# A change to a kernel

A Trainium2 kernel in Tile. Each change is traced through the code before it is run; then its result is given, and at the end why.

## The inputs

From the reference program:

~~~python
D_MODEL = 1024
BATCH = 1
SEQ = 512
DEPTH = 1
CHUNK = 64
N_PREV_CHUNKS = 8
BAND = (N_PREV_CHUNKS + 1) * CHUNK
HEAD_DIM = 64
H_A = 8
H_B = 4
V_DIM_B = 2 * HEAD_DIM
W_A = H_A * HEAD_DIM
QK_B = H_B * 2 * HEAD_DIM
W_B = H_B * V_DIM_B
REL_CLIP = 128
N_REL = 2 * REL_CLIP + 1
ROT_DIM = HEAD_DIM // 4
ROPE_THETA = 500000.0
D_FF = 4 * D_MODEL
Q_BLOCK = 128
LN_EPS = 1e-5
RMS_EPS = 1e-5
NEG_INF = -1e30
DEEPNORM_ALPHA = (2.0 * DEPTH) ** 0.25
DEEPNORM_BETA = (8.0 * DEPTH) ** -0.25
N_GATES = 2
IN_COLS = 3 * W_A + 2 * QK_B + W_B + N_GATES * D_MODEL
GDN_HEADS = 4
GDN_HEAD_DIM = 128
GDN_WIDTH = GDN_HEADS * GDN_HEAD_DIM
GDN_CONV = 4
GDN_CHUNK = 64
DIL_HEADS = 8
DIL_HEAD_DIM = 64
DIL_WIDTH = DIL_HEADS * DIL_HEAD_DIM
DIL_PATTERNS = ((128, 1), (512, 4), (2048, 16))
BAND_BLOCK = 128
MIX_WIDTH = GDN_WIDTH + DIL_WIDTH
IN_COLS_2 = 3 * GDN_WIDTH + GDN_WIDTH + 2 * GDN_HEADS + 3 * DIL_WIDTH
D_FF_2 = 2816
FFN_CONV = 3
EPS = 1e-6
_drawn_inputs = setup_inputs
def setup_inputs(seed=0):
    out = dict(first_inputs(seed))
    for name, value in second_inputs(seed + 1).items():
        if name != "x":
            out[name + "_2"] = value
    return out
def setup_inputs(seed=0):
    import zlib
    import numpy as np
    out = dict(_drawn_inputs(seed))
    spreads = {}
    factors = {'b_gate': 5.35,
     'rel_bias': 2.824,
     'lambda_q1': 64.0,
     'lambda_q2': 3.346,
     'lambda_k2': 5.142,
     'subln_g': 3.553,
     'norm1_w_2': 3.73,
     'gdn_norm_w_2': 6.157,
     'norm2_w_2': 10.81,
     'final_norm_w_2': 8.017}
    for name, (base, spread) in spreads.items():
        noise = np.random.default_rng([zlib.crc32(name.encode()), seed]).standard_normal(out[name].shape)
        drawn = base * np.exp(spread * noise) if base else spread * noise
        out[name] = __import__('jax').numpy.asarray(drawn.astype(out[name].dtype))
    for name, factor in factors.items():
        out[name] = (out[name] * factor).astype(out[name].dtype)
    return out
~~~

## The kernel

This version passes the check below. Parts that the changes do not touch are left out, as marked.

~~~python
import math
from contextlib import ExitStack
import numpy as np
import concourse.bass as bass
import concourse.tile as tile
from concourse import mybir
F32 = mybir.dt.float32
F32R = mybir.dt.float32r
I32 = mybir.dt.int32
AF = mybir.ActivationFunctionType
ALU = mybir.AluOpType
AX = mybir.AxisListType
PSUM = bass.MemoryType.PSUM
P = 128
S = 512
D = 1024
ALPHA = 2.0 ** 0.25
BIG = 1.0e30
C_BG = 0
C_SUB = C_BG + 16
C_ROT = C_SUB + 1
C_CQ = C_ROT + 4
C_CF = C_CQ + 12 * 4
C_GN = C_CF + 44 * 3
N_COLS = C_GN + 1
N_MASKS = 2 * P + 2 + 64 + 2 * P
LIMIT = {"T": 4, "PT": 2, "ra": 3, "rb": 1, "sc": 2, "tr": 2, "pv": 1}
KN = {'p0': 12, 'q0': 48, 'p1': 56, 'q1': 60, 'p2': 120, 'q2': 150, 'p3': 156, 'q3': 160, 'ahead': 3, 'pu': 1.6, 'du': 1.4, 'tr': 1.8, 'gs': 1.5, 'gp': 1.3, 'so': 1.0, 'gf': 1.0, 'ch': 1.3, 'gg': 1.0, 'up': 1.0, 'cv': 1.0, 'ln': 1.0, 'gn': 1.0, 'ro': 1.6, 'a_gap': 6.4, 'd_gap': 5.5, 'l_gap': 4.6, 'p_gap': 4.5, 's_gap': 2.0, 'f_gap': 2.5, 'wlo': 1.2}
class Order:
    def __init__(self):
        self.clock, self.tasks, self.held, self.queues = 0.0, [], {}, {}
    def spawn(self, gen, wait=0.0):
        task = [self.clock + wait, gen]
        self.tasks.append(task)
        return task
    def defer(self, wait, fn):
        def one():
            fn()
            return
            yield
        return self.spawn(one(), wait)
    def step(self, task):
        try:
            task[0] = self.clock + next(task[1])
        except StopIteration:
            self.tasks.remove(task)
    def did(self):
        for task in list(self.tasks):
            if task in self.tasks and task[0] <= self.clock:
                self.step(task)
    def first(self):
        task = min(self.tasks, key=lambda x: x[0])
        self.clock = max(self.clock, task[0])
        if self.clock > 5000:
            raise RuntimeError(f"{self.held} {self.queues} " + str([g.gi_frame.f_locals.get("i") for _, g in self.tasks]) + str([(g.gi_code.co_name, g.gi_frame.f_lineno) for _, g in self.tasks]))
        self.step(task)
    def finish(self, tasks):
        while any(task in self.tasks for task in tasks):
            self.first()
    def ends(self, tasks):
        while any(task in self.tasks for task in tasks):
            yield 0.2
    def force(self, task):
        while task in self.tasks:
            self.step(task)
    def drain(self):
        while self.tasks:
            self.first()
    def lease(self, tag, n=1, urgent=False):
        queue, me = self.queues.setdefault(tag, []), object()
        queue.insert(0 if urgent else len(queue), me)
        while queue[0] is not me or self.held.get(tag, 0) + n > LIMIT[tag]:
            yield 0.1
        queue.pop(0)
        self.held[tag] = self.held.get(tag, 0) + n
    def grab(self, tag):
        while self.held.get(tag, 0) + 1 > LIMIT[tag]:
            self.first()
        self.held[tag] = self.held.get(tag, 0) + 1
    def free(self, tag, n=1):
        self.held[tag] -= n
class Halves:
    def __init__(self, tiles):
        self.tiles = tiles
    def __getitem__(self, key):
        p, k, t = key
        if isinstance(k, slice):
            return self.tiles[k.start // 4][p, k.start % 4:k.start % 4 + k.stop - k.start, t]
        return self.tiles[k // 4][p, k % 4, t]
class Weights:
    def __init__(self, tc, ctx, order, wts, raw_bufs=4, bufs=4, ahead=None):
        self.nc, self.order, self.wts, self.n = tc.nc, order, wts, wts.shape[0]
        self.raw_p = ctx.enter_context(tc.tile_pool(name="wraw", bufs=raw_bufs))
        self.hi_p = ctx.enter_context(tc.tile_pool(name="whi", bufs=bufs))
        self.lo_p = ctx.enter_context(tc.tile_pool(name="wlo", bufs=bufs))
        self.loaded = self.made = self.used = 0
        self.raw, self.parts, self.tasks = {}, {}, {}
        self.raw_bufs, self.ahead = raw_bufs, int(KN["ahead"])
    def load(self, upto):
        while self.loaded < min(upto, self.n):
            c = self.loaded
            t = self.raw_p.tile([P, 1024], F32, tag="raw", name=f"raw{c}")
            self.nc.sync.dma_start(out=t, in_=self.wts[c])
            self.raw[c] = t
            self.loaded += 1
    def make(self, upto):
        while self.made < min(upto, self.n):
            c = self.made
            self.made += 1
            self.load(c + 1)
            hi = self.hi_p.tile([P, 1024], F32R, tag="hi", name=f"whi{c}")
            lo = self.lo_p.tile([P, 1024], F32R, tag="lo", name=f"wlo{c}")
            self.parts[c] = (hi, lo)
            self.nc.scalar.copy(hi, self.raw[c])
            self.tasks[c] = self.order.defer(KN["wlo"], lambda c=c, hi=hi, lo=lo: self.rest(c, hi, lo))
    def rest(self, c, hi, lo):
        eng = self.nc.gpsimd if any(KN[f"p{i}"] <= c < KN[f"q{i}"] for i in range(4)) else self.nc.vector
        eng.tensor_tensor(lo, self.raw.pop(c), hi.bitcast(F32), ALU.subtract)
        self.load(c + 1 + self.raw_bufs)
    def take(self, n):
        c = self.used
        self.make(c + (n if n > 1 else 1 + self.ahead))
        for i in range(n):
            self.order.force(self.tasks.pop(c + i))
        self.used += n
        return [self.parts.pop(c + i) for i in range(n)]
def build(tc, A):
    with ExitStack() as ctx:
        with tc.manual_schedule():
            body(tc, ctx, A)
def body(tc, ctx, A):
    nc = tc.nc
    out = A["out"]
    order = Order()
    spawn, defer, did, finish, drain = order.spawn, order.defer, order.did, order.finish, order.drain
    lease, grab, free = order.lease, order.grab, order.free
    W = Weights(tc, ctx, order, A["wts"])
    const = ctx.enter_context(tc.tile_pool(name="const", bufs=1))
    big = ctx.enter_context(tc.tile_pool(name="big", bufs=1))
    att = ctx.enter_context(tc.tile_pool(name="att", bufs=2))
    sm = ctx.enter_context(tc.tile_pool(name="sm", bufs=4))
    ps = ctx.enter_context(tc.tile_pool(name="ps", bufs=1, space=PSUM))
    dram = ctx.enter_context(tc.tile_pool(name="dr", bufs=1, space=bass.MemoryType.DRAM))
    tt, stt, ts_ = nc.vector.tensor_tensor, nc.vector.scalar_tensor_tensor, nc.vector.tensor_scalar
    act = nc.scalar.activation
    uid = [0]
    def nm(s):
        uid[0] += 1
        return f"{s}_{uid[0]}"
    def slot(tag, shape=(P, S), dt=F32):
        return big.tile(list(shape), dt, tag=tag, name=nm(tag))
    def tmp(tag, shape=(P, S), dt=F32):
        return att.tile(list(shape), dt, tag=tag, bufs=LIMIT[tag], name=nm(tag))
    def mm():
        return ps.tile([P, S], F32, tag="mm", bufs=3, name=nm("mm"))
    def bank(tag):
        return ps.tile([P, S], F32, tag=tag, bufs=LIMIT[tag], name=nm(tag))
    def small(tag, n=1, dt=F32, bufs=4):
        return sm.tile([P, n], dt, tag=tag, bufs=bufs, name=nm(tag))
    def mmul(o, l, r, start, stop):
        n = 1
        for d in r.shape[1:]:
            n *= d
        order.clock += max(n, 128) / 2400.0 * (1 if l.dtype == F32R else 4)
        nc.tensor.matmul(o, l, r, start=start, stop=stop)
    def transposes(o, srcs):
        for j, s in enumerate(srcs):
            order.clock += 0.109
            nc.tensor.transpose(o[:, j * P:(j + 1) * P], s, ident)
    def mm3(o, l, r, first, last):
        (lh, ll), (rh, rl) = l, r
        mmul(o, lh, rh, first, False)
        mmul(o, lh, rl, False, False)
        mmul(o, ll, rh, False, last)
    def proj_f(n, X, evac, kt=8, halves=None):
        def cols_of(s, k):
            return slice((s * kt + k) * P, (s * kt + k + 1) * P)
        j = 0
        if halves:
            ws = W.take(4)
            os = [mm(), mm(), mm(), bank("pv")]
            for half in range(2):
                halves[half]()
                ts = slice(256 * half, 256 * half + 256)
                for i in range(4):
                    wh, wl = ws[i]
                    for k in range(8):
                        c = cols_of(0, k)
                        mm3(os[i][:, ts], (wh[:, c], wl[:, c]), (X[0][:, k, ts], X[1][:, k, ts]), k == 0, k == 7)
                        if k % 2:
                            did()
                    if half:
                        W.make(W.used + i + 1)
                        evac(i, os[i])
            j = 4
        while j < n:
            (wh, wl), = W.take(1)
            for s in range(8 // kt):
                o = mm()
                for k in range(kt):
                    c = cols_of(s, k)
                    mm3(o, (wh[:, c], wl[:, c]), (X[0][:, k, :], X[1][:, k, :]), k == 0, k == kt - 1)
                    did()
                evac(j, o)
                j += 1
# ... lines 206 to 224 left out
    def whole(X):
        return [(lambda k, x=x: x[:, k, :]) for x in X]
    def split(hi, lo, src):
        nc.scalar.copy(hi, src)
        tt(lo, src, hi.bitcast(F32), ALU.subtract)
    def rsqrt(v, y, t, pool=False):
        yi = y.bitcast(I32)
        ts_(yi, v.bitcast(I32), 1, None, ALU.logical_shift_right)
        ts_(yi, yi, -1.0, float(0x5F3759DF), ALU.mult, ALU.add)
        for _ in range(3):
            if pool:
                nc.gpsimd.tensor_tensor(t, y, y, ALU.mult)
                nc.gpsimd.tensor_tensor(t, t, v, ALU.mult)
                nc.gpsimd.tensor_scalar(t, t, -0.5, 1.5, ALU.mult, ALU.add)
                nc.gpsimd.tensor_tensor(y, y, t, ALU.mult)
            else:
                tt(t, y, y, ALU.mult)
                stt(t, t, -0.5, v, ALU.mult, ALU.mult)
                stt(y, t, 1.5, y, ALU.add, ALU.mult)
        return y
# ... lines 245 to 249 left out
    ident = const.tile([P, P], F32, name="ident")
    nc.sync.dma_start(out=ident, in_=A["ident"])
    cols = const.tile([P, N_COLS], F32, name="cols")
    nc.sync.dma_start(out=cols, in_=A["cols"])
    X = [slot("Xh", (P, 8, S), F32R), slot("Xl", (P, 8, S), F32R)]
# ... lines 255 to 264 left out
    hb = const.tile([P, 16], F32, name="hb")
    lamn = const.tile([P, 1], F32, name="lamn")
    sub8 = const.tile([P, 1], F32, name="sub8")
# ... lines 268 to 308 left out
    def score_max(T, sc, strip, m):
        N = T.shape[1]
        nc.vector.tensor_tensor_reduce(T, sc[:, :N], strip[:, S - N:], -1.0, 3.0e38, ALU.add, ALU.min, accum_out=m)
    def head_pair(N):
        n = 1 if N <= 256 else 2
        def heads(get):
            ts = [get() for _ in range(n)]
            return [ts[0][:, :N], ts[1][:, :N] if n == 2 else ts[0][:, N:2 * N]]
        return n, heads
    def pair_unit(i, hp, q, k, v, strips, pv, dst, may, ready):
        N = (i + 1) * P
# ... lines 320 to 329 left out
        T = heads(lambda: tmp("T"))
# ... lines 331 to 342 left out
        tr = heads(lambda: bank("tr"))
# ... lines 344 to 348 left out
        PT = heads(lambda: tmp("PT"))
# ... lines 350 to 357 left out
        while pv[i] is None or i not in ready:
# ... lines 359 to 366 left out
        if pv[i][1] == 4:
            yield KN["pu"] * (0.2)
            late = not may() and "parked" not in pv
            if late:
                pv["parked"] = True
                yield from lease("ra")
                O = tmp("ra")
# ... lines 374 to 380 left out
            free("ra" if late else "pv")
    def pair_attention(q, k, v, strips, dst, gap, may=lambda: True, ready=range(4)):
        pv, units = {}, []
        for i in range(4):
            for hp in range(4):
                units.append(spawn(pair_unit(i, hp, q, k, v, strips, pv, dst, may, ready)))
                yield gap
        yield from order.ends(units)
# ... lines 389 to 400 left out
    OA = [slot("E0", (P, 4, S), F32R), slot("E1", (P, 4, S), F32R)]
# ... lines 402 to 405 left out
    perm = list(range(8, 16)) + list(range(8)) + list(range(16, 32))
    def rope(dst, scale):
        def evac(j, o):
            grab("ra")
            a = tmp("ra")
            act(a, o, AF.Copy, scale=scale)
            def rest():
                yield KN["ro"] * (0.8)
                d = dst[:, j, :]
                b = tmp("rb")
                nc.vector.stream_shuffle(b, a, perm)
                tt(d, a, ropeC, ALU.mult)
                free("ra")
                tt(b, b, ropeS, ALU.mult)
                tt(d, d, b, ALU.add)
# ... lines 421 to 427 left out
    def gate(n):
        def evac(j, o):
            j += n
            g = gt[j // 4][:, j % 4, :]
            act(g, o, AF.Tanh, bias=hb[:, j:j + 1], scale=0.5)
            gates[j] = g
        return evac
    OB = []
    def diff_unit(i, h, pv, keep):
        N = (i + 1) * P
# ... lines 438 to 450 left out
        T = heads(lambda: tmp("T"))
# ... lines 452 to 463 left out
        tr = bank("tr")
# ... lines 465 to 468 left out
        PT = tmp("PT")
# ... lines 470 to 489 left out
        O = tmp("ra")
# ... lines 491 to 502 left out
        tr = bank("tr")
# ... lines 504 to 508 left out
        act(hi, tr3, AF.Copy, scale=sub8)
# ... lines 510 to 512 left out
    def diff_attention(gap):
        pv, keep = {}, {}
        yield from order.ends([attn_a])
        maskb = slot("R")
        keep["mask"] = maskb
        nc.vector.memset(maskb, 0.0)
        nc.vector.memset(maskb[0:64, 448:512], -BIG)
        OB.extend(slot(n, (P, 4, S), F32R) for n in ("H2", "E2"))
        for i in range(4):
            for h in range(4):
                spawn(diff_unit(i, h, pv, keep))
                yield gap
# ... lines 525 to 535 left out
    M = [lambda k, m=m: m[k // 4][:, k % 4, :] for m in Mt]
    def merge(j, o):
        g = gates[8 + j]
        stt(g, g, 1.0, o, ALU.add, ALU.mult)
        tt(g, g, gates[j], ALU.add)
        def rest():
            yield 1.4
            act(M[0](j), g, AF.Copy, scale=0.5)
            yield 0.6
            stt(M[1](j), g, 0.5, M[0](j).bitcast(F32), ALU.mult, ALU.subtract)
        merged.append(spawn(rest()))
    merged = []
    proj_f(8, OB, merge, kt=4)
    finish(merged)
    def rows(tag, *names):
        t = slot(tag, (P, len(names), D))
        for i, n in enumerate(names):
            nc.gpsimd.dma_start(out=t[:, i, :], in_=A[n].to_broadcast([P, D]))
        return [t[:, i, :] for i in range(len(names))]
    epss = const.tile([P, 2], F32, name="epss")
    nc.vector.memset(epss[:, 0:1], 1e-5)
    nc.vector.memset(epss[:, 1:2], 1e-6)
    def inv_root(v, scale, eps, res):
        m, q, r, t = (small(f"ir{i}", bufs=3) for i in range(4))
        ts_(m, v, scale, 1e-5 if eps == 0 else 1e-6, ALU.mult, ALU.add)
        act(q, v, AF.Sqrt, bias=epss[:, eps:eps + 1], scale=scale)
        yield KN["ln"] * (0.3)
        nc.vector.reciprocal(r, q)
        ts_(t, r, r, m, ALU.mult, ALU.mult)
        ts_(t, t, -0.5, 1.5, ALU.mult, ALU.add)
        tt(res, t, r, ALU.mult)
    def layer_norm(y, g, b, st):
        mv, r = small("mv", 2, bufs=3), small("lnr", bufs=3)
        nc.vector.bn_aggr(mv, st)
        yield KN["ln"] * (0.2)
        yield from inv_root(mv[:, 1:2], 1.0, 0, r)
        for c in range(2):
            c = slice(c * S, (c + 1) * S)
            stt(y[:, c], y[:, c], mv[:, 0:1], g[:, c], ALU.subtract, ALU.mult)
            stt(y[:, c], y[:, c], r, b[:, c], ALU.mult, ALU.add)
    def rms(y, o, w):
        ss, r = small("rss", bufs=3), small("rsr", bufs=3)
        act(o, y, AF.Square, accum_out=ss)
        yield KN["ln"] * (1.0)
        yield from inv_root(ss, 1.0 / D, 1, r)
        for c in range(2):
            c = slice(c * S, (c + 1) * S)
            stt(o[:, c], y[:, c], r, w[:, c], ALU.mult, ALU.mult)
    def to_f(y, dst, t):
        ts = slice(t * P, (t + 1) * P)
        for c in range(2):
            yield from lease("sc")
            tr = bank("sc")
            transposes(tr, [y[:, (4 * c + j) * P:(4 * c + j + 1) * P] for j in range(4)])
            split(dst[0][:, 4 * c:4 * c + 4, ts], dst[1][:, 4 * c:4 * c + 4, ts], tr.rearrange("p (j t) -> p j t", j=4))
            free("sc")
    def add_scaled(dst, scale, then=None):
        def evac(g, t, o):
            d = dst[:, t, g * S:(g + 1) * S]
            stt(d, d, scale, o, ALU.mult, ALU.add)
            if then:
                then(g, t)
        return evac
    def each_tile(steps, X, st=None):
        items = {}
        def then(g, t):
            if st:
                nc.vector.bn_stats(st[t][:, 6 * g:6 * g + 6], xt[:, t, g * S:(g + 1) * S])
            if g == 1:
                items[t] = spawn(steps(t, X), 1.4)
        return then, [lambda: finish([items[0], items[1]]), lambda: finish([items[2], items[3]])]
    g1, b1 = rows("E1", "ln1_g", "ln1_b")
    st = [small(f"bn{t}", 12, bufs=1) for t in range(4)]
    X = [slot("Xh", (P, 8, S), F32R), slot("Xl", (P, 8, S), F32R)]
    def ln1(t, X):
        yield from layer_norm(xt[:, t, :], g1, b1, st[t])
        yield KN["ln"] * (2.6)
        yield from to_f(xt[:, t, :], X, t)
    then, halves = each_tile(ln1, X, st)
    for g in range(2):
        proj_t([(g, range(8))], M, add_scaled(xt, ALPHA, then))
    hid, grp, todo = {}, [None], []
    hf = [lambda k, a=a: hid[k][a] for a in range(2)]
    def hidden(k, n):
        if n % 4 == 0:
            grp[0] = [slot(f"H{n // 4 + 4 * a}", (P, 4, S), F32R) for a in range(2)]
        hid[k] = [g[:, n % 4, :] for g in grp[0]]
        return hid[k]
    def ff1(half):
        def evac(j, o):
            grab("ra")
            r = tmp("ra")
            act(r, o, AF.Relu)
            hi, lo = hidden(j + 16 * half, j)
            def rest():
                yield 0.8
                yield from lease("T")
                q = tmp("T")
                tt(q, r, r, ALU.mult)
                free("ra")
                yield 0.8
                nc.scalar.copy(hi, q)
                yield 0.8
                tt(lo, q, hi.bitcast(F32), ALU.subtract)
                free("T")
            todo.append(spawn(rest()))
        return evac
    proj_f(16, X, ff1(0), halves=halves)
    finish(todo)
    for g in range(2):
        proj_t([(g, range(0, 8))], hf, add_scaled(xt, ALPHA))
        proj_t([(g, range(8, 16))], hf, add_scaled(xt, 1.0))
    g2, b2 = rows("E1", "ln2_g", "ln2_b")
    w1, = rows("E2", "norm1_w_2")
    proj_f(16, X, ff1(1))
    finish(todo)
    x2 = dram.tile([P, 4, D], F32, name="x2")
    hn = slot("E0", (P, 2, D))
    X = [slot("Xh", (P, 8, S), F32R), slot("Xl", (P, 8, S), F32R)]
    st = [small(f"bn{t}", 12, bufs=1) for t in range(4)]
    def ln2(t, X):
        yield from layer_norm(xt[:, t, :], g2, b2, st[t])
        yield KN["ln"] * (2.3)
        nc.sync.dma_start(out=x2[:, t, :], in_=xt[:, t, :])
        yield from rms(xt[:, t, :], hn[:, t % 2, :], w1)
        yield KN["ln"] * (1.6)
        yield from to_f(hn[:, t % 2, :], X, t)
    then, halves = each_tile(ln2, X, st)
    proj_t([(0, range(16, 24))], hf, add_scaled(xt, 1.0))
    proj_t([(0, range(24, 32))], hf, add_scaled(xt, 1.0, then))
    proj_t([(1, range(16, 24))], hf, add_scaled(xt, 1.0))
    proj_t([(1, range(24, 32))], hf, add_scaled(xt, 1.0, then))
    def conv(o, c, taps, y):
        act(y, o, AF.Copy, scale=cols[:, c + taps - 1:c + taps])
        yield KN["cv"] * (0.7)
        for d in range(1, taps):
            w = cols[:, c + taps - 1 - d:c + taps - d]
            stt(y[:, d:], o[:, :S - d], w, y[:, d:], ALU.mult, ALU.add)
    misc, fixed = {}, [0]
    def second_inputs():
        m = slot("R", (P, 4 * D))
        at = 0
        for n, w in (("z", 4 * S), ("state", S), ("strip", S), ("cst", N_MASKS), ("fixed", 4 * D)):
            misc[n] = m[:, at:min(at + w, 4 * D)]
            at += w
    def keep(w):
        fixed[0] += w
        return misc["fixed"][:, fixed[0] - w:fixed[0]]
    halfs = [slice(0, 64), slice(64, 128)]
    G = {}
    def to_rows(j, o):
# ... lines 687 to 691 left out
        s = tmp("ra")
        act(s, y, AF.Tanh)
        yield KN["tr"] * (0.7)
        stt(y, s, 1.0, y, ALU.add, ALU.mult)
        free("ra")
        yield KN["tr"] * (0.9)
        yield from lease("tr")
        tr = bank("tr")
        transposes(tr, [y[:, t * P:(t + 1) * P] for t in range(4)])
        free("T")
        yield KN["tr"] * (0.2)
        dst, h = G["qkv"][j // 4], j % 4
        nc.vector.tensor_copy(dst[:, :, h, :], tr.rearrange("p (t d) -> p t d", t=4))
        free("tr")
        if j < 8:
            yield KN["tr"] * (0.8)
            for t in range(4):
                n = (j // 4) * 16 + t * 4 + h
                act(tmp("rb")[:, :P], dst[:, t, h, :], AF.Square, accum_out=ssq[:, n:n + 1])
        if j == 7:
            spawn(gdn_pairs(), 1.0)
    def qkv_a(j, o):
        if j == 0:
            second_loads()
        rows_done.append(spawn(to_rows(j, o)))
        if j == 3:
            spawn(gdn_scalars())
    def rep_t(v):
        return v.rearrange("p (o d) -> p o d", o=1).to_broadcast([P, 4, 64])
    def bc(v, h, n):
        return v.rearrange("p (t h) -> p t h", t=4)[:, :, h].to_broadcast([P, 4, n])
    def gdn_scalars():
        def v3(t):
            return t.rearrange("p (t h) -> p t h", t=4)
        def rep_h(v):
            return v.rearrange("p (o h) -> p o h", o=1).to_broadcast([P, 4, 4])
        nc.scalar.copy(wbh, wba)
        yield KN["gs"] * (1.3)
        tt(wbl, wba, wbh.bitcast(F32), ALU.subtract)
        yield KN["gs"] * (1.3)
        yield from lease("pv")
        o = bank("pv")
        for k in range(8):
            c = slice(8 * k, 8 * k + 8)
            mm3(o[0:8, :], (wbh[:, c], wbl[:, c]), (X[0][:, k, :], X[1][:, k, :]), k == 0, k == 7)
        yield KN["gs"] * (0.2)
        nc.scalar.copy(baf, o[0:8, :])
        free("pv")
        yield KN["gs"] * (0.9)
        yield from lease("pv")
        o = bank("pv")
        for t in range(4):
            nc.tensor.transpose(o[:, t * 8:t * 8 + 8], baf[:, t * P:(t + 1) * P], ident[0:8, 0:8])
        yield KN["gs"] * (0.2)
        beta, x, ax, nea = keep(16), keep(16), keep(16), keep(4)
        ba3 = o[:, 0:32].rearrange("p (t c) -> p t c", t=4)
        ts_(v3(beta), ba3[:, :, 0:4], -1.0, 80.0, ALU.mult, ALU.min)
        tt(v3(x), ba3[:, :, 4:8], rep_h(dtb), ALU.add)
        free("pv")
        stt(ax, x, -1.0, x, ALU.mult, ALU.max)
        yield KN["gs"] * (0.7)
        act(beta, beta, AF.Exp)
        act(ax, ax, AF.Exp, scale=-1.0)
        act(nea, alog, AF.Exp)
        yield KN["gs"] * (0.8)
        z, z2, p, g = keep(16), keep(16), keep(16), keep(16)
        ts_(beta, beta, 1.0, None, ALU.add)
        nc.vector.reciprocal(beta, beta)
        ts_(z, ax, 2.0, None, ALU.add)
        nc.vector.reciprocal(z, z)
        tt(z, z, ax, ALU.mult)
        tt(z2, z, z, ALU.mult)
        ts_(p, z2, 1.0 / 17, None, ALU.mult)
        yield KN["gs"] * (1.5)
        for d in (15, 13, 11, 9, 7, 5, 3):
            stt(p, p, 1.0 / d, z2, ALU.add, ALU.mult)
        yield KN["gs"] * (1.5)
        stt(p, p, 1.0, z, ALU.add, ALU.mult)
        ts_(x, x, 0.0, None, ALU.max)
        stt(p, p, 2.0, x, ALU.mult, ALU.add)
        stt(v3(g), v3(p), -1.0, rep_h(nea), ALU.mult, ALU.mult)
        yield KN["gs"] * (1.2)
        yield from lease("pv")
        o = bank("pv")
        for i, m in enumerate((cum, ones, first, second)):
            mmul(o[:, 16 * i:16 * i + 16], m, g, True, True)
        yield KN["gs"] * (0.2)
        gc, gam, ke, ge = keep(16), keep(16), keep(16), keep(32)
        nc.vector.tensor_copy(gc, o[:, 0:16])
        tt(ke, o[:, 16:32], gc, ALU.subtract)
        yield KN["gs"] * (0.5)
        act(ge, o[:, 32:64], AF.Exp)
        free("pv")
        act(gam, gc, AF.Exp)
        act(ke, ke, AF.Exp)
        yield KN["gs"] * (0.8)
        tt(ke, ke, beta, ALU.mult)
        G.update(beta=beta, g=g, gc=gc, gam=gam, ke=ke, ge=ge)
    def gdn_pairs():
        la = slot("H3", (P, 2, 4, 4, 64))
        G.update(Lt=la[:, 0], at=la[:, 1])
        w = [slot("E0", (P, 2, 4, 256)), slot("E1", (P, 2, 4, 256))]
        G["WQ"] = [w[h // 2][:, h % 2] for h in range(4)]
        G["KQ"] = slot("E2", (P, 2, 8, 2, 64))
        ts_(ssq, ssq, 1e-6, None, ALU.add)
        r = rsqrt(ssq, keep(32), keep(32))
        ts_(r[:, 0:16], r[:, 0:16], 128.0 ** -0.5, None, ALU.mult)
        yield 2.5
        for t in range(4):
            for a, x in ((1, kT), (0, qT)):
                n = 16 * a + 4 * t
                tt(x[:, t], x[:, t], r[:, n:n + 4].to_broadcast([P, 4, P]), ALU.mult)
            yield 1.3
        for h in range(4):
            last = spawn(gdn_pair(h))
            yield KN["p_gap"]
        yield from order.ends([last])
        spawn(gdn_blocks())
    def gdn_pair(h):
        Lt, at, kq = G["Lt"][:, h], G["at"][:, h], G["KQ"][:, h % 2]
        yield from lease("tr", 2, True)
        yield from lease("sc", 1, True)
        yield from lease("T", 1, True)
        o = bank("sc")
        for t in range(4):
            n = 4 * t + h
            for r in halfs:
                mmul(o[r, t * 64:(t + 1) * 64], G["g"][r, n:n + 1].to_broadcast([64, 64]), cum[r, r], True, True)
        ok = bank("tr")
        transposes(ok, [kT[:, t, h, :] for t in range(4)])
        oq = bank("tr")
        transposes(oq, [qT[:, t, h, :] for t in range(4)])
        qd = tmp("T", (P, 4, P))
        nc.gpsimd.tensor_tensor(qd, qT[:, :, h, :], bc(G["gam"], h, P), ALU.mult)
        yield KN["gp"] * (0.2)
        tt(at, o[:, 0:256].rearrange("p (t d) -> p t d", t=4), bc(G["gc"], h, 64), ALU.subtract)
        free("sc")
        stt(at, at, 0.0, rep_t(neg), ALU.min, ALU.add)
        nc.scalar.copy(kq[:, :, 0, :], ok.rearrange("p (n d) -> p n d", n=8))
        nc.scalar.copy(kq[:, :, 1, :], oq.rearrange("p (n d) -> p n d", n=8))
        free("tr", 2)
        yield KN["gp"] * (0.9)
        act(at, at, AF.Exp)
        yield KN["gp"] * (0.4)
        nc.gpsimd.tensor_tensor(at, at, bc(G["beta"], h, 64), ALU.mult)
        yield from lease("sc", 1, True)
        o = bank("sc")
        for n in range(8):
            mmul(o[halfs[n % 2], n // 2 * P:n // 2 * P + P], kq[:, n, 0, :], kq[:, n].rearrange("p a d -> p (a d)"), True, True)
        yield KN["gp"] * (0.9)
        o4 = o.rearrange("p (t a d) -> p t a d", t=4, a=2)
        tt(Lt, o4[:, :, 0, :], at, ALU.mult)
        tt(at, o4[:, :, 1, :], at, ALU.mult)
        free("sc")
        yield KN["gp"] * (1.0)
        yield from lease("tr", 1, True)
        o = bank("tr")
        transposes(o, [qd[:, t, :] for t in range(4)])
        free("T")
        yield KN["gp"] * (0.2)
        nc.vector.tensor_copy(G["WQ"][h][:, :, 64:192], o.rearrange("p (t d) -> p t d", t=4))
        free("tr")
    ld = [dram.tile([P, 16, 16], F32, name=f"ld{i}") for i in range(3)]
    def blocks_of(x):
        x3 = x.rearrange("p h t d -> p (h t) d")
        for i in range(8):
            b = 16 * i % x3.shape[2]
            yield slice(16 * i, 16 * i + 16), x3[16 * i:16 * i + 16, :, b:b + 16]
    def level(h, s):
        nc.gpsimd.tensor_tensor(G["C"][:, h].rearrange("p t (a d) -> p t a d", a=2),
                                G["Lt"][:, h].rearrange("p t (o d) -> p t o d", o=1).to_broadcast([P, 4, 2, 64]),
                                lev[s].rearrange("p (o a d) -> p o a d", o=1, a=2).to_broadcast([P, 4, 2, 64]), ALU.mult)
    def gdn_blocks():
        yield 0.6
        G["U"], G["T"], G["C"] = U, T, _ = [slot(n, (P, 4, 4, P)) for n in ("H7", "E2", "H0")]
        for r, x in blocks_of(G["Lt"]):
            nc.sync.dma_start(out=ld[0][r].rearrange("u j i -> j u i"), in_=x)
        yield from lease("ra", 2, True)
        blk = tmp("ra", (P, 16, 16))
        nc.sync.dma_start(out=blk, in_=ld[0])
        nc.vector.memset(U, 0.0)
        nc.vector.memset(T, 0.0)
        yield 7.0
        for h in range(4):
            level(h, 0)
        yield from lease("PT", 1, True)
        tu = tmp("PT", (P, 2, 16, 16))
        tb, ub = tu[:, 0], tu[:, 1]
        m = tmp("ra", (P, 16, 16))
        nc.vector.memset(tb, 0.0)
        nc.vector.memset(tb.rearrange("p i c -> p (i c)")[:, 0:256:17], 1.0)
        ts_(blk, blk, -1.0, None, ALU.mult)
        for i in range(1, 16):
            w = m[:, 0:i, 0:i]
            tt(w, tb[:, 0:i, 0:i].rearrange("p j c -> p c j"),
               blk[:, 0:i, i].rearrange("p (o j) -> p o j", o=1).to_broadcast([P, i, i]), ALU.mult)
            nc.vector.tensor_reduce(tb[:, i, 0:i], w, AX.X, ALU.add)
            if i % 4 == 3:
                yield 0.8 + i * 0.08
        free("ra", 2)
        nc.vector.tensor_copy(ub, tb.rearrange("p i c -> p c i"))
        yield 0.5
        for i, x in enumerate((tb, ub)):
            nc.sync.dma_start(out=ld[1 + i], in_=x)
        free("PT")
        for i, y in enumerate((T, U)):
            for r, y_ in blocks_of(y):
                nc.sync.dma_start(out=y_, in_=ld[1 + i][r].rearrange("u i c -> i u c"))
        yield 7.5
        sols = []
        for h in range(4):
            sols.append(spawn(gdn_solve(h)))
            yield KN["s_gap"]
        yield from order.ends(sols)
        G["uv"] = slot("E2", (P, 4, 4, P))
        ends = []
        for h in range(4):
            ends.append(spawn(gdn_finish(h)))
            yield KN["f_gap"]
        yield from order.ends(ends)
        G["chain"] = spawn(gdn_chain())
    def gdn_solve(h):
        C, U, T = (G[n][:, h] for n in "CUT")
        def prod(lhs, rhs):
            o = bank("sc").rearrange("p (t d) -> p t d", t=4)
            for t in range(4):
                mmul(o[:, t, :], lhs[:, t, :], rhs[:, t, :], True, True)
            return o
        yield from lease("T", 1, True)
        x = tmp("T", (P, 4, P))
        for s in range(2):
            yield from lease("sc", 1, True)
            o = prod(C, T)
            if s == 0:
                level(h, 1)
            yield KN["so"] * (0.2)
            nc.scalar.copy(x, o)
            free("sc")
            yield KN["so"] * (0.8)
            yield from lease("sc", 2 - s, True)
            o = prod(x, U)
            if s == 0:
                o2 = prod(U, x)
            yield KN["so"] * (0.2)
            tt(U, U, o, ALU.subtract)
            free("sc")
            if s == 0:
                tt(T, T, o2, ALU.subtract)
                free("sc")
                yield KN["so"] * (1.3)
        free("T")
    def gdn_finish(h):
        U, WQ = G["U"], G["WQ"][h]
        yield from lease("T", 1, True)
        yield from lease("tr", 1, True)
        gk = tmp("T", (P, 4, P))
        tt(gk, kT[:, :, h, :], bc(G["gam"], h, P), ALU.mult)
        nc.gpsimd.tensor_tensor(kT[:, :, h, :], kT[:, :, h, :], bc(G["ke"], h, P), ALU.mult)
        o = bank("tr")
        for t in range(4):
            mmul(o[:, t * P:(t + 1) * P], U[:, h, t, :], vT[:, t, h, :], True, True)
        yield KN["gf"] * (0.6)
        nc.scalar.copy(G["uv"][:, :, h, :], o.rearrange("p (t d) -> p t d", t=4))
        free("tr")
        yield from lease("sc", 1, True)
        o = bank("sc").rearrange("p (t d) -> p t d", t=4)
        for t in range(4):
            mmul(o[:, t, :], gk[:, t, :], U[:, h, t, :], True, True)
        free("T")
        yield KN["gf"] * (0.2)
        nc.scalar.copy(WQ[:, :, 0:64], o[:, :, 0:64])
        nc.vector.tensor_copy(WQ[:, :, 192:256], o[:, :, 64:128])
        free("sc")
    second_inputs()
    rows_done = []
    cst = misc["cst"]
    cum, ones = cst[:, 0:P], cst[:, P:2 * P]
    first, second = (cst[:, 2 * P + i:2 * P + i + 1].to_broadcast([P, P]) for i in range(2))
    neg, *lev = (cst[:, 258 + a:258 + b] for a, b in ((0, 64), (64, 192), (192, 320)))
    dtb, alog, ssq = keep(4), keep(4), keep(32)
    qT, kT, vT = G["qkv"] = [slot(f"H{i}", (P, 4, 4, P)) for i in range(3)]
    baf = big.tile([8, S], F32, tag="H3", name="baf")
    wba = keep(64)
    wb2 = slot("H7", (P, 2, 64), F32R)
    wbh, wbl = wb2[:, 0], wb2[:, 1]
    def second_loads():
        nc.gpsimd.dma_start(out=wba, in_=A["w_ba"])
        nc.gpsimd.dma_start(out=dtb, in_=A["dt_bias_2"].to_broadcast([P, 4]))
        nc.gpsimd.dma_start(out=alog, in_=A["a_log_2"].to_broadcast([P, 4]))
        nc.gpsimd.dma_start(out=misc["cst"], in_=A["masks"])
        nc.gpsimd.dma_start(out=misc["strip"], in_=A["strip"])
    proj_f(12, X, qkv_a, halves=halves)
    qd = slot("H4", (P, 4, S))
    kd = slot("H5", (P, 4, S))
    vd = slot("H6", (P, 4, S))
    proj_f(4, X, lambda j, o: act(qd[:, j, :], o, AF.Copy, scale=0.125))
    proj_f(4, X, lambda j, o: nc.vector.tensor_copy(kd[:, j, :], o))
    def gdn_chain():
        uv, kend = G["uv"], kT
        u_all = slot("H0", (P, 4, 4, P))
        og = G["og"] = slot("H2", (P, 4, S))
        normed = []
        state = misc["state"]
        st4 = state.rearrange("p (h d) -> p h d", h=4)
        nc.vector.memset(state, 0.0)
        ge3 = G["ge"].rearrange("p (a t h) -> p a t h", a=2, t=4)
        for n in range(8):
            t, a = n // 2, n % 2
            r, ro = halfs[a], halfs[1 - a]
            u = u_all[r, t]
            yield from lease("sc", 1, True)
            o = bank("sc")
            o3 = o.rearrange("p (h d) -> p h d", h=4)
            for h in range(4):
                mmul(o3[:, h, :], G["WQ"][h][:, t, a * P:(a + 1) * P], st4[:, h, :], True, True)
            nc.gpsimd.tensor_tensor(st4, st4, ge3[:, a, t, :].to_broadcast([P, 4, P]), ALU.mult)
            yield KN["ch"] * (0.2)
            tt(u, uv[r, t], o3[r], ALU.subtract)
            nc.scalar.copy(og[ro, t, :], o[ro, :])
            free("sc")
            yield KN["ch"] * (0.8)
            if n < 7:
                yield from lease("tr", 1, True)
                s = bank("tr")
                for h in range(4):
                    mmul(s[:, h * P:(h + 1) * P], kend[r, t, h, :], u[:, h, :], True, True)
                yield KN["ch"] * (0.2)
                tt(state, state, s, ALU.add)
                free("tr")
            yield from lease("sc", 1, True)
            o = bank("sc")
            for h in range(4):
                mmul(o[ro, h * P:(h + 1) * P], G["at"][r, h, t, :], u[:, h, :], True, True)
            yield KN["ch"] * (0.4)
            tt(og[ro, t, :], og[ro, t, :], o[ro, :], ALU.add)
            free("sc")
            if a:
                normed.append(spawn(gdn_norm(t), 0.8))
        yield from order.ends(normed + z_done)
        OA.extend(slot(n, (P, 4, S), F32R) for n in ("H0", "H1"))
        gated = []
        for t in range(4):
            gated.append(spawn(gdn_gate(t)))
            yield 1.0
        yield from order.ends(gated)
    def gdn_norm(t):
        og = G["og"][:, t, :]
        ss = small("gss", 4, bufs=2)
        for h in range(4):
            act(tmp("rb")[:, :P], og[:, h * P:(h + 1) * P], AF.Square, accum_out=ss[:, h:h + 1])
        yield KN["gn"] * (1.2)
        nc.gpsimd.tensor_scalar(ss, ss, 4.0 / 128, 4e-6, ALU.mult, ALU.add)
        r = rsqrt(ss, small("sr", 4, bufs=2), small("st", 4, bufs=2), pool=True)
        o3 = og.rearrange("p (h d) -> p h d", h=4)
        nc.gpsimd.tensor_tensor(o3, o3, r.to_broadcast([P, 4, P]), ALU.mult)
    def gdn_gate(t):
        og = G["og"]
        yield from lease("tr", 1, True)
        yield from lease("ra", 1, True)
        tr = bank("tr")
        transposes(tr, [og[:, t, j * P:(j + 1) * P] for j in range(4)])
        yield KN["gg"] * (0.2)
        tr4 = tr.rearrange("p (j a t) -> p j a t", j=4, a=2)
        q = tmp("ra", (P, 4, 2, 64))
        z4 = szF.rearrange("p j (t a d) -> p j t a d", t=4, a=2)[:, :, t]
        for a in range(2):
            stt(q[:, :, a, :], tr4[:, :, 1 - a, :], cols[:, C_GN:C_GN + 1], z4[:, :, a, :], ALU.mult, ALU.mult)
        free("tr")
        yield KN["gg"] * (0.8)
        ts = slice(t * P, (t + 1) * P)
        q = q.rearrange("p j a t -> p j (a t)")
        nc.scalar.copy(OA[0][:, :, ts], q)
        yield KN["gg"] * (0.6)
        tt(OA[1][:, :, ts], q, OA[0][:, :, ts].bitcast(F32), ALU.subtract)
        free("ra")
    def silu_z(j, o):
        grab("ra")
        a = tmp("ra")
        act(a, o, AF.Tanh, scale=0.5)
        def rest():
            yield 0.7
            stt(szF[:, j, :], a, 1.0, o, ALU.add, ALU.mult)
            free("ra")
        z_done.append(spawn(rest()))
    def dilated():
        yield from pair_attention(qd, kd, vd, lambda h: misc["strip"], OB, KN["l_gap"], lambda: "z" in G, vd_done)
    z_done, OA, OB = [], [], []
    szF = misc["z"].rearrange("p (j t) -> p j t", j=4)
    vd_done = []
    def dilated_v(g, t, o):
        nc.scalar.copy(vd[:, t, :], o)
        vd_done.append(t)
        if t == 0:
            spawn(dilated())
    proj_t([(0, range(8))], whole(X), dilated_v)
    proj_f(4, X, silu_z)
    G["z"] = True
    o = slot("Xh", (P, 2, 4, S), F32R)
    OB.extend(o[:, i] for i in range(2))
    xt = slot("Xl", (P, 4, D))
    nc.sync.dma_start(out=xt, in_=x2)
    while "chain" not in G:
        order.first()
    finish([G["chain"]])
    proj_t([(g, range(4)) for g in range(2)], whole(OA), add_scaled(xt, 1.0))
    drain()
    w2, = rows("H2", "norm2_w_2")
    hn = slot("E2", (P, 2, D))
    X = [Halves([slot(n, (P, 4, S), F32R) for n in a]) for a in (("E0", "E1"), ("H3", "H7"))]
    def rms2(t, X):
        yield from rms(xt[:, t, :], hn[:, t % 2, :], w2)
        yield KN["ln"] * (1.5)
        yield from to_f(hn[:, t % 2, :], X, t)
    then, halves = each_tile(rms2, X)
    proj_t([(g, range(4)) for g in range(2)], whole(OB), add_scaled(xt, 1.0, then))
    gate_y = [None]
    def up_tile(j, o, k, parts):
        yield from lease("T")
        y = tmp("T")
        yield from conv(o, C_CF + 3 * (k + 22 * (j % 2)), 3, y)
        yield KN["up"] * (1.6)
        if j % 2 == 0:
            act(y, y, AF.Silu)
            gate_y[0] = y
            return
        hi, lo = parts
        tt(y, y, gate_y[0], ALU.mult)
        free("T")
        yield KN["up"] * (0.8)
        nc.scalar.copy(hi, y)
        yield KN["up"] * (0.7)
        tt(lo, y, hi.bitcast(F32), ALU.subtract)
        free("T")
    def up(k0):
        def evac(j, o):
            k = k0 + j // 2
            todo.append(spawn(up_tile(j, o, k, hidden(k, k - k0) if j % 2 else None)))
        return evac
    proj_f(24, X, up(0), halves=halves)
    finish(todo)
    for g in range(2):
        for k0 in (0, 6):
            proj_t([(g, range(k0, k0 + 6))], hf, add_scaled(xt, 1.0))
    w3, = rows("R", "final_norm_w_2")
    proj_f(20, X, up(12))
    finish(todo)
    y = slot("Xh", (P, 2, D))
    def final(t, X):
        yield from rms(xt[:, t, :], y[:, t % 2, :], w3)
        nc.sync.dma_start(out=out.rearrange("b (t p) d -> p (b t) d", p=P)[:, t, :], in_=y[:, t % 2, :])
    then, _ = each_tile(final, None)
# ... lines 1143 to 1146 left out
def host(inputs):
    import numpy as np
    I = {k: np.asarray(v) for k, v in inputs.items()}
    chunks = []
    def f8(w, c0, n):
        for j in range(n):
            a = w[:, c0 + j * P:c0 + (j + 1) * P].reshape(8, P, P)
            chunks.append(a.transpose(1, 0, 2).reshape(P, 1024))
    def f4(w):
        for j in range(w.shape[1] // 256):
            a = w[:, j * 256:(j + 1) * 256].reshape(4, P, 2, P)
            chunks.append(a.transpose(1, 2, 0, 3).reshape(P, 1024))
    def tt(w, c0, groups, ks):
        for g in range(groups):
            for k in list(ks)[::2]:
                a = w[k * P:(k + 2) * P, c0 + g * S:c0 + (g + 1) * S].reshape(2, P, S)
                chunks.append(a.transpose(1, 0, 2).reshape(P, 1024))
    w = I["w_in"][0]
    f8(w, 0, 4)
# ... lines 1166 to 1194 left out
    def taps(v):
        return v.reshape(v.shape[0], -1, P).transpose(2, 1, 0).reshape(P, -1)
    def per(v):
        return v.reshape(-1, P).T
# ... lines 1199 to 1212 left out
    j6, t6 = j % 64, np.arange(64)[None, :]
    masks.append(np.where(j6 <= t6, 0.0, -BIG).astype(np.float32))
    for s in (16, 32):
        masks.append(((j // (2 * s) == t // (2 * s)) & (j % (2 * s) < s) & (t % (2 * s) >= s)).astype(np.float32))
    d = 384 + j - np.arange(S)[None, :]
    rel = I["rel_bias"][0][:, np.clip(d, -128, 128) + 128]
# ... lines 1219 to 1221 left out
    A = {
# ... lines 1223 to 1238 left out
def kernel(**inputs):
# ... lines 1240 to 1245 left out
    for name, a in host(inputs).items():
        arrays[f"in_{name}_dram"] = a
        aps[name] = nc.dram_tensor(f"in_{name}_dram", a.shape, _mybir.dt.from_np(a.dtype), kind="ExternalInput").ap()
    aps["out"] = nc.dram_tensor("out_0_dram", (1, S, D), F32, kind="ExternalOutput").ap()
# ... lines 1250 to 1254 left out
~~~

## The check

Each version is built for the chip and then run in the instruction-level simulator with its race detector on. The run must end, and the outputs must be finite and agree with the reference within bounds. A version can fail by a data race, a semaphore race, a deadlock, NaN or inf, wrong values, a read of memory that it has not written, or a refusal by the build. The simulator fills memory that was never written with NaN and refuses most reads of bytes that still belong to an earlier tile. Tile gives a tile its slot at its first write; tiles of one tag take their slots in the order in which the code first writes them, while other ready work may be reordered; a deadlock over slots is found when the kernel is built.

## Change 1, to the kernel above

~~~diff
--- before.py
+++ after.py
@@ -25,7 +25,7 @@
 N_COLS = C_GN + 1
 N_MASKS = 2 * P + 2 + 64 + 2 * P
 LIMIT = {"T": 4, "PT": 2, "ra": 3, "rb": 1, "sc": 2, "tr": 2, "pv": 1}
-KN = {'p0': 12, 'q0': 48, 'p1': 56, 'q1': 60, 'p2': 120, 'q2': 150, 'p3': 156, 'q3': 160, 'ahead': 3, 'pu': 1.6, 'du': 1.4, 'tr': 1.8, 'gs': 1.5, 'gp': 1.3, 'so': 1.0, 'gf': 1.0, 'ch': 1.3, 'gg': 1.0, 'up': 1.0, 'cv': 1.0, 'ln': 1.0, 'gn': 1.0, 'ro': 1.6, 'a_gap': 6.4, 'd_gap': 5.5, 'l_gap': 4.6, 'p_gap': 4.5, 's_gap': 2.0, 'f_gap': 2.5, 'wlo': 1.2}
+KN = {'rw': 0.3, 'b1': 5.0, 'b2': 6.0, 'p0': 12, 'q0': 48, 'p1': 56, 'q1': 60, 'p2': 120, 'q2': 150, 'p3': 156, 'q3': 160, 'ahead': 3, 'pu': 1.6, 'du': 1.4, 'tr': 1.8, 'gs': 1.5, 'gp': 1.3, 'so': 1.0, 'gf': 1.0, 'ch': 1.3, 'gg': 1.0, 'up': 1.0, 'cv': 1.0, 'ln': 1.0, 'gn': 1.0, 'ro': 1.6, 'a_gap': 6.4, 'd_gap': 5.5, 'l_gap': 6, 'p_gap': 4.5, 's_gap': 2.0, 'f_gap': 2.5, 'wlo': 1.2}
 class Order:
     def __init__(self):
         self.clock, self.tasks, self.held, self.queues = 0.0, [], {}, {}
@@ -708,8 +708,8 @@
             for t in range(4):
                 n = (j // 4) * 16 + t * 4 + h
                 act(tmp("rb")[:, :P], dst[:, t, h, :], AF.Square, accum_out=ssq[:, n:n + 1])
-        if j == 7:
-            spawn(gdn_pairs(), 1.0)
+        if 4 <= j < 8:
+            spawn(gdn_pair(j - 4), 0.6)
     def qkv_a(j, o):
         if j == 0:
             second_loads()
@@ -787,27 +787,29 @@
         yield KN["gs"] * (0.8)
         tt(ke, ke, beta, ALU.mult)
         G.update(beta=beta, g=g, gc=gc, gam=gam, ke=ke, ge=ge)
-    def gdn_pairs():
+    def pair_tiles():
         la = slot("H3", (P, 2, 4, 4, 64))
         G.update(Lt=la[:, 0], at=la[:, 1])
         w = [slot("E0", (P, 2, 4, 256)), slot("E1", (P, 2, 4, 256))]
         G["WQ"] = [w[h // 2][:, h % 2] for h in range(4)]
         G["KQ"] = slot("E2", (P, 2, 8, 2, 64))
-        ts_(ssq, ssq, 1e-6, None, ALU.add)
-        r = rsqrt(ssq, keep(32), keep(32))
-        ts_(r[:, 0:16], r[:, 0:16], 128.0 ** -0.5, None, ALU.mult)
-        yield 2.5
-        for t in range(4):
-            for a, x in ((1, kT), (0, qT)):
-                n = 16 * a + 4 * t
-                tt(x[:, t], x[:, t], r[:, n:n + 4].to_broadcast([P, 4, P]), ALU.mult)
-            yield 1.3
-        for h in range(4):
-            last = spawn(gdn_pair(h))
-            yield KN["p_gap"]
-        yield from order.ends([last])
-        spawn(gdn_blocks())
+        G["U"] = slot("H7", (P, 4, 4, P))
+        nc.gpsimd.memset(G["U"], 0.0)
     def gdn_pair(h):
+        v, r, room = (keep(8) for _ in range(3))
+        s4 = ssq.rearrange("p (a t h) -> p a t h", a=2, t=4)
+        ts_(v[:, 0:4], s4[:, 0, :, h], 1e-6, 128.0, ALU.add, ALU.mult)
+        ts_(v[:, 4:8], s4[:, 1, :, h], 1e-6, None, ALU.add)
+        yield KN["gp"] * (0.4)
+        rsqrt(v, r, room, pool=True)
+        yield KN["gp"] * (2.0)
+        for x, c in ((kT, 4), (qT, 0)):
+            tt(x[:, :, h, :], x[:, :, h, :], r[:, c:c + 4].to_broadcast([P, 4, P]), ALU.mult)
+        yield KN["gp"] * (1.2)
+        while "gc" not in G or len(paired) < h - 1:
+            yield 0.2
+        if h == 0:
+            pair_tiles()
         Lt, at, kq = G["Lt"][:, h], G["at"][:, h], G["KQ"][:, h % 2]
         yield from lease("tr", 2, True)
         yield from lease("sc", 1, True)
@@ -851,6 +853,9 @@
         yield KN["gp"] * (0.2)
         nc.vector.tensor_copy(G["WQ"][h][:, :, 64:192], o.rearrange("p (t d) -> p t d", t=4))
         free("tr")
+        paired.append(h)
+        if len(paired) == 4:
+            spawn(gdn_blocks())
     ld = [dram.tile([P, 16, 16], F32, name=f"ld{i}") for i in range(3)]
     def blocks_of(x):
         x3 = x.rearrange("p h t d -> p (h t) d")
@@ -863,15 +868,15 @@
                                 lev[s].rearrange("p (o a d) -> p o a d", o=1, a=2).to_broadcast([P, 4, 2, 64]), ALU.mult)
     def gdn_blocks():
         yield 0.6
-        G["U"], G["T"], G["C"] = U, T, _ = [slot(n, (P, 4, 4, P)) for n in ("H7", "E2", "H0")]
+        U = G["U"]
+        G["T"], G["C"] = T, _ = [slot(n, (P, 4, 4, P)) for n in ("E2", "H0")]
         for r, x in blocks_of(G["Lt"]):
             nc.sync.dma_start(out=ld[0][r].rearrange("u j i -> j u i"), in_=x)
         yield from lease("ra", 2, True)
         blk = tmp("ra", (P, 16, 16))
         nc.sync.dma_start(out=blk, in_=ld[0])
-        nc.vector.memset(U, 0.0)
-        nc.vector.memset(T, 0.0)
-        yield 7.0
+        nc.gpsimd.memset(T, 0.0)
+        yield KN["b1"]
         for h in range(4):
             level(h, 0)
         yield from lease("PT", 1, True)
@@ -887,7 +892,7 @@
                blk[:, 0:i, i].rearrange("p (o j) -> p o j", o=1).to_broadcast([P, i, i]), ALU.mult)
             nc.vector.tensor_reduce(tb[:, i, 0:i], w, AX.X, ALU.add)
             if i % 4 == 3:
-                yield 0.8 + i * 0.08
+                yield KN["rw"]
         free("ra", 2)
         nc.vector.tensor_copy(ub, tb.rearrange("p i c -> p c i"))
         yield 0.5
@@ -897,7 +902,7 @@
         for i, y in enumerate((T, U)):
             for r, y_ in blocks_of(y):
                 nc.sync.dma_start(out=y_, in_=ld[1 + i][r].rearrange("u i c -> i u c"))
-        yield 7.5
+        yield KN["b2"]
         sols = []
         for h in range(4):
             sols.append(spawn(gdn_solve(h)))
@@ -963,7 +968,7 @@
         nc.vector.tensor_copy(WQ[:, :, 192:256], o[:, :, 64:128])
         free("sc")
     second_inputs()
-    rows_done = []
+    rows_done, paired = [], []
     cst = misc["cst"]
     cum, ones = cst[:, 0:P], cst[:, P:2 * P]
     first, second = (cst[:, 2 * P + i:2 * P + i + 1].to_broadcast([P, P]) for i in range(2))
@@ -980,12 +985,6 @@
         nc.gpsimd.dma_start(out=alog, in_=A["a_log_2"].to_broadcast([P, 4]))
         nc.gpsimd.dma_start(out=misc["cst"], in_=A["masks"])
         nc.gpsimd.dma_start(out=misc["strip"], in_=A["strip"])
-    proj_f(12, X, qkv_a, halves=halves)
-    qd = slot("H4", (P, 4, S))
-    kd = slot("H5", (P, 4, S))
-    vd = slot("H6", (P, 4, S))
-    proj_f(4, X, lambda j, o: act(qd[:, j, :], o, AF.Copy, scale=0.125))
-    proj_f(4, X, lambda j, o: nc.vector.tensor_copy(kd[:, j, :], o))
     def gdn_chain():
         uv, kend = G["uv"], kT
         u_all = slot("H0", (P, 4, 4, P))
@@ -1073,10 +1072,16 @@
             stt(szF[:, j, :], a, 1.0, o, ALU.add, ALU.mult)
             free("ra")
         z_done.append(spawn(rest()))
+    z_done, OA, OB = [], [], []
+    szF = misc["z"].rearrange("p (j t) -> p j t", j=4)
+    proj_f(12, X, qkv_a, halves=halves)
+    qd = slot("H4", (P, 4, S))
+    kd = slot("H5", (P, 4, S))
+    vd = slot("H6", (P, 4, S))
+    proj_f(4, X, lambda j, o: act(qd[:, j, :], o, AF.Copy, scale=0.125))
+    proj_f(4, X, lambda j, o: nc.scalar.copy(kd[:, j, :], o))
     def dilated():
         yield from pair_attention(qd, kd, vd, lambda h: misc["strip"], OB, KN["l_gap"], lambda: "z" in G, vd_done)
-    z_done, OA, OB = [], [], []
-    szF = misc["z"].rearrange("p (j t) -> p j t", j=4)
     vd_done = []
     def dilated_v(g, t, o):
         nc.scalar.copy(vd[:, t, :], o)
~~~

### Trace

1. The diff in order.
 - `KN`: adds `rw`, `b1`, `b2`; `l_gap` goes from 4.6 to 6.
 - `to_rows`: each j of 4..7 spawns `gdn_pair(j - 4)` instead of one `gdn_pairs` at j = 7.
 - `gdn_pairs` becomes `pair_tiles`: slots H3, E0, E1, E2 and now H7 (`U`), with a gpsimd memset.
 - `gdn_pair`: norm per head with three `keep(8)`, two wait conditions, and `pair_tiles` at h = 0. Its end appends to `paired`; the fourth append spawns `gdn_blocks`.
 - `gdn_blocks`: U comes from `G`, T is zeroed on gpsimd, and the waits shrink.
 - `proj_f(12)` and the qd/kd projections move below `gdn_chain`, `gdn_norm`, `gdn_gate` and `silu_z`; `z_done, OA, OB` and `szF` move above them; the kd copy moves to ScalarE.

2. Space in `fixed`. R has 4096 columns; z 2048, state 512, strip 512 and cst 578 leave 446. Kept: 4 + 4 + 32 + 64 = 104; `gdn_scalars` takes 52 + 64 + 80 = 196, giving 300; the four heads add 4 × 24 = 96. That is 396 of 446, so nothing runs past the tile.

3. Head arithmetic. `n = (j // 4) * 16 + t * 4 + h` matches `"p (a t h)"` with a = 2, t = 4. For h = 2, q columns are 2, 6, 10, 14 and k columns 18, 22, 26, 30. `v[:, 0:4]` is (ss + 1e-6) · 128, whose inverse root carries 128^-0.5; `v[:, 4:8]` is plain. `((kT, 4), (qT, 0))` uses the right halves, and `r[:, c:c + 4].to_broadcast([P, 4, P])` matches `x[:, :, h, :]`. Values agree with the removed code.

4. Legality on gpsimd. `rsqrt(v, r, room, pool=True)` and both memsets touch SBUF only; the Trainium skill's PSUM page bars GpSimd from PSUM alone. The kd copy reads PSUM on ScalarE, which that page's access table allows.

5. Are the ssq columns of q head h written before head h reads them? `to_rows(h)` is spawned four projections before `to_rows(h + 4)`, about 5.1 clock units each (24 matmuls × 0.213), and both run the same printed waits. The spawn follows the k squares by 0.6. Closed for the printed part; the head of `to_rows` is left out.

6. Could head 1 meet a missing `G["Lt"]`? For h = 1 `len(paired) < 0` is false, so only `"gc" not in G` holds it back. Head 0 is earlier in `tasks`, and `did` walks that list in order with 0.64 of clock between calls, above the 0.2 poll. Head 0 therefore reaches `pair_tiles` first. Head 2 waits for one finished head and head 3 for two, which guards `KQ[:, h % 2]` as long as heads finish in order; their starts lie about 5 apart.

7. Slot reuse. H3 held `baf` and H7 held `wbh`/`wbl`. Both are last read in `gdn_scalars` before `G.update(... gc=gc ...)`, and `pair_tiles` follows `"gc"`. E0, E1 and E2 held `hn`, g2/b2 and w1, read by `ln2`, which both `halves` finish. H0 and E2 are taken in `gdn_blocks` after all four heads have appended, so qT and KQ have no later reads.

8. Leases. `gdn_pair` takes tr 2, sc 1, T 1 in turn, while `to_rows` holds T when it asks for tr. A cycle needs four T holders at once. With roughly 8 units per `to_rows` and one every 5.1, about two are alive, plus an earlier head. No cycle appears. `gdn_blocks` takes 2 of 3 ra and then PT; one ra stays free for `to_rows`.

9. Names. `gdn_chain`, `gdn_norm`, `gdn_gate`, `szF` and `z_done` now exist before the first `did` of `proj_f(12)`, so an early chain raises no name error. Existing is not the same as filled, however.

10. Does the chain still find z complete? The only guard is `yield from order.ends(normed + z_done)`. That list is built once, when the eighth step is over. `z_done` grows only in `silu_z`, called from `proj_f(4, X, silu_z)` after qkv, q, k and v. `gdn_gate(t)` reads `szF.rearrange(...)[:, :, t]`, all four j. If the list is built before the fourth `silu_z`, a gate is issued ahead of the write it needs, and Tile has no earlier write to order it after.

11. Counting in projection time from the first j: j = 7 ends near 41, j = 11 near 61, kd near 102, v near 123, the z tiles near 128 to 143. Tasks' own matmuls lengthen the clock for both sides.

12. The chain's side. Before: from j = 7, about 8 for `to_rows`, 1.0, 2.5, 5.2, then 13.5 of `p_gap` to the last head, about 30. Now: 8 + 0.6 + 1.3 × 3.6 = 13.3, some 17 earlier. `b1` saves 2, the rows 6.1 − 1.2 = 4.9, `b2` 1.5. The chain starts about 25 units sooner. Nothing between `gdn_blocks` and the gates gained a wait for z.

13. One chain step: yields 1.3 × 1.6 = 2.1, rounded up by `did` to about 3.2, plus twelve fp32 matmuls of 0.213, about 5.8. Eight steps take about 46, of which 20 is its own matmul time, so projections advance only some 26 meanwhile. After heads near clock 80, blocks near 96, solves near 121 and finishes near 140, inserted matmuls leave projections near 85 at chain start and near 111 at its end. That is before the first `silu_z`.

14. Correction on certainty: the same count puts the old chain's end near 129, which is also early, yet that version passes. The estimate is therefore short by at least 14, through lease contention with `dilated` and the omitted `proj_t` and `to_rows` waits. The new version needs about 25 more slack than that, and no printed line supplies it.

15. What the early gate would read: columns 0..2047 of the R tile, not written under `misc`. R earlier held other tiles, `maskb` not the only one, so stale bytes are met.

16. Weighing. Steps 2 to 9 close. The open place is the once-built `normed + z_done` with a chain moved about 25 units ahead of z. The likely failure is a read of `szF` before `silu_z` writes it, met as an unwritten or stale read. The omitted waits could still hold the chain back, so the forecast is a lean and not a certainty.

Verdict before the run: it reads memory that it has not written, or goes out of bounds (chance of passing: 45 in 100).

### Result

The version read memory that it had not written, or went out of bounds.

~~~text
RuntimeError: Attempt to read data for sbuf tensor R_678_5718 (id: 808) accessed memory that's potentially conflicting with
  - R_429_2690 (line 151, 
~~~

## Trying a fix

Step 10 found it: the read is of R_678_5718 (id 808), likely `szF` in `gdn_gate`; R_429_2690 on the second, cut line is the earlier R tile. The list `normed + z_done` must wait until all four `silu_z` calls were made, which `G["z"]` marks.

~~~diff
--- before.py
+++ after.py
@@ -1027,4 +1027,6 @@
             if a:
                 normed.append(spawn(gdn_norm(t), 0.8))
+        while "z" not in G:
+            yield 0.2
         yield from order.ends(normed + z_done)
         OA.extend(slot(n, (P, 4, S), F32R) for n in ("H0", "H1"))
~~~

`G["z"]` is set only after `proj_f(4, X, silu_z)` has appended four tasks, so the list is then complete and each gate is issued after its `szF` writes. The waiting chain holds no lease, and the main line reaches the flag without it, so no circle appears. No space total changes. The remaining risk is a second fault in the earlier heads, or one of R_678's other parts being the one read, since the message is cut. Chance of passing: 86 in 100.

The patched version passed the check.

The run confirms that holding the chain until `G["z"]` ends the refused read; the patched version was not run on a chip. It cures the fault. `gdn_gate` reads all four j, and the flag is set directly after the fourth `silu_z`, so hardly any order beyond the need is added. The earlier heads, the gpsimd memsets and the shorter waits stay; only the chain's tail waits. The cut message does not show the reader. The patch holds back only the `OA` slots and the `gdn_gate` calls, and `gdn_gate` reads R only through `szF`, so the pass points to that read.

## Why change 1 failed

The rule that decides: a read must be issued after the write that fills it, since Tile orders a read only after writes already issued. It comes from the code and the check's refusal of bytes not yet written. Before the change the same once-built list stood, protected only by the chain's later arrival. A chip would be harmed (not run): gates would multiply by leftover bytes.

The trace in hindsight. The forecast was right. Step 10 decided it, and the patched version confirms its line.

Step 5 is false in "four projections before `to_rows(h + 4)`, about 5.1 clock units each": the printed `halves` branch evacuates j = 0..3 about 2.56 apart, so the lead is about 12.8 for h = 0, rising to 20.5 for h = 3. Step 8's "one every 5.1" is false for the same four, which come every 2.56. Neither fault changes the close.

Step 14's "near 129", and the 14 taken from it, have no printed derivation and do not follow from the steps before: 129 lies 18 past step 13's 111, while step 12's 25, added whole, gives 136, a shortfall of 7 against 143. Steps 13 and 14 rested on estimates, with `proj_t` and part of `to_rows` left out.

The result settles the doubt in step 16: the unseen waits did not hold the chain back far enough.

To carry over. When a change moves one generator earlier, or a producer later, check each wait built from a list at a single moment, such as `normed + z_done`: every producer whose write is needed after the wait must have appended by then. An order that comes only from the build's clock is enough while it holds, as it did before the change; a condition keeps it when the waits change.
